# A change to a kernel

A Trainium2 kernel in Tile. Each change is traced through the code before it is run; then its result is given, and at the end why.

## The inputs

From the reference program:

~~~python
D_MODEL = 1024
BATCH = 1
SEQ = 256
DEPTH = 1
RMS_EPS = 1e-6
NEG_INF = -1e30
S5_WIDTH = D_MODEL // 2
S5_GROUP = 16
S5_GROUPS = S5_WIDTH // S5_GROUP
S5_STATE = 64
N_Q_HEADS = 16
N_KV_HEADS = 4
HEAD_DIM = 64
Q_PER_KV = N_Q_HEADS // N_KV_HEADS
WINDOW = 128
ATTN_BLOCK = 128
N_BUCKETS = 32
MAX_DISTANCE = 128
PEER_HEADS = 8
PEER_KEY_DIM = 128
N_SUB_KEYS = 128
N_EXPERTS = N_SUB_KEYS * N_SUB_KEYS
PEER_TOPK = 16
PEER_TOKEN_BLOCK = 128
Q_WIDTH = N_Q_HEADS * HEAD_DIM
KV_WIDTH = N_KV_HEADS * HEAD_DIM
GATE_WIDTH = 2 * D_MODEL
IN_WIDTH = S5_WIDTH + Q_WIDTH + 2 * KV_WIDTH + GATE_WIDTH
DEPTH_2 = 2
NSA_HEADS = 8
NSA_KV_GROUPS = 2
NSA_HEAD_DIM = 64
NSA_BRANCHES = 3
CMP_BLOCK = 32
CMP_STRIDE = 16
CMP_HIDDEN = 256
SEL_BLOCK = 64
N_SELECT = 16
N_LOCAL = 2
WINDOW_2 = 512
NSA_Q_CHUNK = 64
MLA_HEADS = 8
MLA_NOPE_DIM = 64
MLA_ROPE_DIM = 32
MLA_V_DIM = 64
Q_LORA_RANK = 256
KV_LORA_RANK = 128
D_FF = 4 * D_MODEL
ROPE_THETA = 10000.0
NORM_EPS = 1e-6
def setup_inputs(seed=0):
    out = dict(first_inputs(seed))
    for name, value in second_inputs(seed + 1).items():
        if name != "x":
            out[name + "_2"] = value
    return out
def setup_inputs(seed=0):
    import zlib
    import numpy as np
    out = dict(_drawn_inputs(seed))
    spreads = {}
    factors = {'ln1_g': 5.991,
     'b_gate': 8.0,
     's5_lambda_re': 64.0,
     's5_lambda_im': 3.126,
     's5_log_step': 3.26,
     's5_b_re': 4.4,
     's5_b_im': 4.4,
     's5_c_re': 4.396,
     's5_c_im': 4.386,
     'q_norm_g': 8.0,
     'k_norm_g': 8.0,
     'rel_bias_table': 4.192,
     'attn_sinks': 3.594,
     'ln2_g': 8.0,
     'peer_w_query': 3.226,
     'peer_sub_keys': 3.242,
     'peer_u': 3.562,
     'peer_v': 3.293,
     'cmp_pos_k_2': 7.139,
     'mla_q_norm_2': 7.682,
     'mla_kv_norm_2': 3.202,
     'nsa_out_norm_2': 17.093,
     'mla_out_norm_2': 16.419,
     'mlp_norm_2': 2.875}
    for name, (base, spread) in spreads.items():
        noise = np.random.default_rng([zlib.crc32(name.encode()), seed]).standard_normal(out[name].shape)
        drawn = base * np.exp(spread * noise) if base else spread * noise
        out[name] = __import__('jax').numpy.asarray(drawn.astype(out[name].dtype))
    for name, factor in factors.items():
        out[name] = (out[name] * factor).astype(out[name].dtype)
    return out
~~~

## The kernel

This version passes the check below. Parts that the changes do not touch are left out, as marked.

~~~python
import numpy as np
from contextlib import ExitStack
import concourse.bass as bass
import concourse.tile as tile
from concourse import mybir
F32 = mybir.dt.float32
F32R = mybir.dt.float32r
F16 = mybir.dt.float16
U32 = mybir.dt.uint32
AF = mybir.ActivationFunctionType
OP = mybir.AluOpType
AX = mybir.AxisListType
PSUM = bass.MemoryType.PSUM
DRAM = bass.MemoryType.DRAM
T = 256
# ... lines 16 to 22 left out
PU = 'vg vg gv'
PU1 = 'vg'
# ... lines 25 to 27 left out
P2 = 'vg'
P3 = 'v vg'
P5 = 'vg'
N_S = 3
# ... lines 32 to 41 left out
CT = 'ss'
# ... lines 43 to 46 left out
TO = (0,2)
KO = (2,3)
HOLD = 2
NS = 9
TAIL = 2
B1 = 'vg'
B2 = 'v g'
# ... lines 54 to 60 stand in the diff
AT2 = 0
# ... lines 62 to 70 stand in the diff
EARLY = 1
PV = 'gv vg'
PF2 = 'v g'
class Stream:
    def __init__(self, tc, raw, parts, n_raw, n_parts):
        self.nc = tc.nc
        self.raw, self.parts = raw, parts
# ... lines 78 to 81 left out
    def add(self, ap, width, lo):
        self.pieces.append((ap, width, lo))
    def _loads(self, most=None):
        free = self.n_split
        for j in range(self.n_get, self.n_split):
            if self.pieces[j][2] is None:
                free = j
                break
        while self.n_load < min(len(self.pieces), free + (most or self.R)):
            ap, w, _ = self.pieces[self.n_load]
# ... lines 92 to 95 left out
    def _split(self):
# ... lines 97 to 103 left out
        if lo_eng is None:
# ... lines 105 to 109 left out
        for c in range(0, w, n):
            x = slice(c, c + n)
            nc.scalar.copy(hi[:, x], src[:, x])
            eng = nc.vector if lo_eng[c // n % len(lo_eng)] == "v" else nc.gpsimd
            eng.tensor_tensor(out=lo[:, x], in0=src[:, x], in1=hi[:, x].bitcast(F32), op=OP.subtract)
# ... lines 115 to 121 left out
    def get(self, hold=False):
        if not hold:
            self.run_ahead()
        r = self.hl.pop(self.n_get)
        self.n_get += 1
        return r
class Background:
# ... lines 129 to 131 left out
    def add(self, gen):
        self.q.append(gen)
# ... lines 134 to 143 left out
    def step(self, n=1):
        for _ in range(n):
            while self.q and not self._next(self.q[0]):
                pass
# ... lines 148 to 150 left out
class Banks:
    def __init__(self, pool, *banks):
        self.pool, self.banks, self.n = pool, banks, 0
    def tile(self, shape, dt, name, tag=None):
        b = self.banks[self.n % len(self.banks)]
        self.n += 1
        return self.pool.tile(shape, dt, name=name, tag=f"bank{b}", bufs=1)
# ... lines 158 to 164 left out
class Kernel:
    def __init__(self, tc, a, out):
        self.tc, self.nc, self.a, self.out = tc, tc.nc, a, out
    def mm3(self, ps, wh, wl, xh, xl, first, last):
        t = self.nc.tensor
        t.matmul(ps, wh, xh, start=first, stop=False)
        t.matmul(ps, wh, xl, start=False, stop=False)
        t.matmul(ps, wl, xh, start=False, stop=last)
# ... lines 173 to 184 stand in the diff
                step()
    def gemm_n(self, widths, kt, k_per, xh, xl, evict, step=None, hold=0):
        t = self.nc.tensor
        left = len(widths) * (kt // k_per)
        for b, n in enumerate(widths):
# ... lines 190 to 208 stand in the diff
            for i in range(2):
                for h in held:
                    mm(i, *h)
                evict(b, i, ps[i][:, :n])
    def gemm_acc(self, ks, lhs, ps, evict, start=True, tail=TAIL):
        t = self.nc.tensor
        held = []
        def mm(i, k, w, first, last, half=(0, 1)):
            xh, xl = lhs(k)
            ts = slice(128 * i, 128 * i + 128)
            for n in half:
                ns = slice(512 * n, 512 * n + 512)
                t.matmul(ps[i][n], xh[:, ts], w[0][:, ns], start=first, stop=False)
                t.matmul(ps[i][n], xh[:, ts], w[1][:, ns], start=False, stop=False)
                t.matmul(ps[i][n], xl[:, ts], w[0][:, ns], start=False, stop=last)
        for j, k in enumerate(ks):
            w = self.S.get(hold=len(held) > 0)
            if j < len(ks) - tail:
                for i in range(2):
                    mm(i, k, w, j == 0, j == len(ks) - 1)
            else:
                held.append((j, k, w))
        for i in range(2):
            for n in range(2):
                for j, k, w in held:
                    mm(i, k, w, j == 0, j == len(ks) - 1, (n,))
                evict(n, i, ps[i][n])
    def banks(self, *banks):
        return Banks(self.psum, *banks)
    def tokens(self):
        return [self.stay.tile([128, 8, T], F32R, name=n, tag=n) for n in ("xh", "xl")]
    def row_half(self):
        return self.stay.tile([128, 512], F32, name="xr", tag="xr", bufs=XR)
    def acc4(self, *banks):
        b = self.banks(*banks)
# ... lines 244 to 258 stand in the diff
        with self.tc.high_priority():
            if scale is None:
                nc.vector.tensor_tensor(out=hs, in0=ps, in1=hs, op=OP.add)
            else:
                nc.vector.scalar_tensor_tensor(hs, ps, scale, hs, op0=OP.mult, op1=OP.add)
            if sums:
# ... lines 265 to 270 stand in the diff
        for k0 in range(0, n, 4):
            m = min(4, n - k0)
            ps = tp.tile([128, 4, 128], F32, name="tp", tag="tp")
            for k in range(m):
                x = src[:, (k0 + k) * 128:(k0 + k + 1) * 128]
                if rev is None:
                    self.nc.tensor.transpose(ps[:, k], x, self.ident)
# ... lines 278 to 284 stand in the diff
                                     op0=OP.add, op1=OP.add)
        out = v[:, 1:2] if out is None else out
        self.power(out, v[:, 0:1])
        return out
    def norm_h(self, i, gain, xh, xl, tp):
        with self.tc.high_priority():
            self.scaled_t(i, gain, xh, xl, tp, self.rstd(i))
    def gained(self, i, gain, xh, xl, tp):
        with self.tc.high_priority():
            self.scaled_t(i, gain, xh, xl, tp, None)
    def scaled_t(self, i, gain, xh, xl, tp, r):
        for b in range(2):
            xr = self.row_half()
            ns = slice(512 * b, 512 * b + 512)
            x, g = self.h[:, i, ns], gain[:, ns]
            if r is not None:
                self.nc.vector.scalar_tensor_tensor(xr, x, r, g, op0=OP.mult, op1=OP.mult)
            else:
# ... lines 303 to 309 stand in the diff
        nc.vector.tensor_copy(x, self.rstd(i).to_broadcast([128, 128]))
        ps = tp.tile([128, 4, 128], F32, name="tp", tag="tp")
        nc.tensor.transpose(ps[:, 0], x, self.ident)
        nc.scalar.copy(out[:, 128 * i:128 * i + 128], ps[:, 0])
    def rms(self, x, gain, out):
        nc = self.nc
        n = x.shape[-1]
        v = self.small.tile([128, 4], F32, name="nx", tag="nx", bufs=4)
        nc.scalar.activation(out, x, AF.Square, accum_out=v[:, 0:1])
        nc.vector.tensor_scalar(v[:, 1:2], v[:, 0:1], 1.0 / n, 1e-6, op0=OP.mult, op1=OP.add)
        self.power(v[:, 2:3], v[:, 1:2])
        nc.vector.scalar_tensor_tensor(out, x, v[:, 2:3], gain, op0=OP.mult, op1=OP.mult)
    def next_gain(self, name):
        self.gain = self.bcast(self.const, self.a[name], D, "gain")
# ... lines 324 to 327 left out
    def build(self):
        tc, nc, a = self.tc, self.nc, self.a
        with ExitStack() as ctx:
            self.const = ctx.enter_context(tc.tile_pool(name="const", bufs=1))
# ... lines 332 to 334 left out
            self.stay = ctx.enter_context(tc.tile_pool(name="stay", bufs=1))
            self.psum = ctx.enter_context(tc.tile_pool(name="psum", bufs=1, space=PSUM))
            self.dram = ctx.enter_context(tc.tile_pool(name="dram", bufs=1, space=DRAM))
            self.S = Stream(tc, raw, parts, N_RAW, N_PARTS)
            self.plan()
            self.mhalf = self.const.tile([128, 1], F32, name="mhalf")
            nc.vector.memset(self.mhalf, -0.5)
# ... lines 342 to 351 left out
    def load_const(self, name, shape, pool=None, ap=None, tag=None):
        t = (pool or self.const).tile(shape, F32, name=name, tag=tag or name)
        self.nc.sync.dma_start(t, self.a[name] if ap is None else ap)
        return t
    def plan(self):
        S, a = self.S, self.a
        def add(name, lo, width=1024, first=0):
            w = a[name]
# ... lines 360 to 368 stand in the diff
        add("w_out", B3)
        add("peer_w_query", B4, first=FG)
        for i in range(128):
            p = (PU1 if i < NU1 else PU).split()
            S.add(a["peer_u"][i], 1024, p[i % len(p)])
        pv = a["peer_v"].rearrange("(p i) d -> p (i d)", i=128)
        for i in range(128):
            S.add(pv[:, i * 1024:(i + 1) * 1024], 1024, PV.split()[i % len(PV.split())])
        for l in range(2):
# ... lines 378 to 380 left out
            S.add(a[f"w_kv_up_{l}"], 1024, LK)
            add(f"w_in_q_{l}", P2)
            add(f"w_in_k_{l}", P3, 768)
            for n in "kv":
                add(f"cmp_w1_{n}_{l}", None)
# ... lines 386 to 388 left out
    def block1(self):
        tc, nc, a = self.tc, self.nc, self.a
        with ExitStack() as ctx:
            w = ctx.enter_context(tc.tile_pool(name="b1", bufs=1))
            b = self.banks
            self.acc, self.tp, self.sc, self.op = b(0, 1, 2), b(6, 7), b(3, 4), b(5)
# ... lines 395 to 397 left out
    def mixers(self, w):
        tc, nc, a, tp = self.tc, self.nc, self.a, self.tp
        if EARLY == 0:
            self.S.run_ahead()
        if EARLY == 1:
            self.S._loads(1)
        s5p = w.tile([128, 560], F32, name="s5p", tag="S", bufs=N_S)
# ... lines 405 to 409 left out
        oh = w.tile([33, 384], F32, name="oh", tag="P", bufs=2)
        nc.sync.dma_start(oh, a["bucket"])
        self.S.run_ahead()
        s5c = w.tile([128, 1028], F32, name="s5c")
        nc.sync.dma_start(s5c, a["s5p"][:, 560:1588])
        self.vecs = self.load_const("vecs", [128, 16])
# ... lines 416 to 439 stand in the diff
        nc.vector.tensor_scalar(hb, self.vecs, 0.5, None, op0=OP.mult)
        at = Background(tc)
        at.add(self.attn1(w, t))
        cnt = [0]
        def step():
            cnt[0] += 1
# ... lines 446 to 452 stand in the diff
        gl = [w.tile([128, 4, T], F32R, name=f"gl{n}", tag="bu", bufs=2) for n in range(2)]
        sb = w.tile([128, 4, T], F32, name="sb", tag="kd")
        def glu(m, ps):
            if m < 4:
                nc.scalar.activation(sb[:, m], ps, AF.Tanh, scale=0.5)
                return
            m -= 4
            z = w.tile([128, T], F32, name="z", tag="z", bufs=2)
            nc.vector.scalar_tensor_tensor(z, sb[:, m], 1.0, ps, op0=OP.add, op1=OP.mult)
            nc.scalar.activation(gl[0][:, m], z, AF.Copy, scale=0.5)
            nc.vector.scalar_tensor_tensor(gl[1][:, m], z, 0.5, gl[0][:, m].bitcast(F32), op0=OP.mult, op1=OP.subtract)
        self.gemm_t(4, 4, self.y[0], self.y[1], glu, step=lambda: at.step(AT2))
        self.gemm_t(4, 4, gl[0], gl[1], lambda m, ps: nc.vector.scalar_tensor_tensor(
            gates[:, m], gates[:, m], 1.0, ps, op0=OP.add, op1=OP.mult), step=lambda: at.step(AT3))
        at.drain()
        ah, al = self.tokens()
        for i in range(2):
            self.transposed_parts(t.o[:, i], i, ah, al, tp, self.rev)
        mh = w.tile([128, 8, T], F32R, name="mh", tag="bias")
        ml = w.tile([128, 8, T], F32R, name="ml", tag="qtok")
        def mix(m, ps):
# ... lines 474 to 476 left out
            nc.scalar.copy(mh[:, m], z)
            nc.gpsimd.tensor_tensor(out=ml[:, m], in0=z, in1=mh[:, m].bitcast(F32), op=OP.subtract)
        self.gemm_t(8, 8, ah, al, mix)
        return mh, ml
    def reduce_angle(self, w, r, ang, tmp):
# ... lines 482 to 484 left out
        c2 = float(np.float16(2 * np.pi - c1))
        c3 = 2 * np.pi - c1 - c2
        v.tensor_scalar(tmp, ang, float(1 / (2 * np.pi)), magic, op0=OP.mult, op1=OP.add)
        v.tensor_scalar(tmp, tmp, magic, None, op0=OP.subtract)
        for c, src in ((c1, ang), (c2, r), (c3, r)):
            v.scalar_tensor_tensor(r, tmp, -c, src, op0=OP.mult, op1=OP.add)
    def s5_tables(self, w, p, pc, nlist):
# ... lines 492 to 495 left out
        cre, cim = pc[:, 0:512], pc[:, 512:1024]
# ... lines 497 to 506 left out
        v.tensor_tensor(out=t0, in0=r, in1=th_hi.bitcast(F32), op=OP.subtract)
        n = 25
        big = w.tile([128, 5, 16, n], F32, name="bigang", tag="gates")
        ang, rr, kk, lo, sh = [big[:, i] for i in range(5)]
        nb = nlist.unsqueeze(1).to_broadcast([128, 16, n])
        v.tensor_tensor(out=ang, in0=th_hi.bitcast(F32).unsqueeze(2).to_broadcast([128, 16, n]), in1=nb, op=OP.mult)
        v.tensor_tensor(out=lo, in0=t0.unsqueeze(2).to_broadcast([128, 16, n]), in1=nb, op=OP.mult)
        flat = lambda x: x.rearrange("p a b -> p (a b)")
        self.reduce_angle(w, flat(rr), flat(ang), flat(kk))
# ... lines 516 to 524 left out
        yield
# ... lines 526 to 538 left out
        tt(t0, t0, t1, OP.subtract)
        tt(ci, t0, rden, OP.mult)
        bw = w.tile([128, 2, 16, 16], F32, name="bw", tag="P", bufs=2)
        bx = w.tile([128, 2, 16, 2, 16], F32, name="bx", tag="s5x", bufs=2)
        nc.gpsimd.memset(bx, 0.0)
        b3 = lambda x: x.rearrange("p (j c) -> p j c", c=16)
        crb = cr.unsqueeze(2).to_broadcast([128, 16, 16])
        cib = ci.unsqueeze(2).to_broadcast([128, 16, 16])
        for part, (x, z, op) in enumerate(((br, bi, OP.subtract), (bi, br, OP.add))):
            tt(bw[:, 0], b3(x), crb, OP.mult)
            tt(bw[:, 1], b3(z), cib, OP.mult)
            for g in range(2):
                q = slice(64 * g, 64 * g + 64)
                tt(bx[q, part, :, g], bw[q, 0], bw[q, 1], op)
        yield
        bb = self.bb = w.tile([128, 2, 4, 128], F32, name="bb")
        for part in range(2):
            ps = self.tp.tile([128, 4, 128], F32, name="tp", tag="tp")
            for t in range(4):
                nc.tensor.transpose(ps[:, t], bx[:, part, 4 * t:4 * t + 4].rearrange("p j g c -> p (j g c)"), self.ident)
            nc.scalar.copy(bb[:, part], ps)
        cn = self.cn = w.tile([128, 16, 32], F32, name="cn")
        c4 = lambda x: x.rearrange("p (j c) -> p j c", c=32)
        self.cre, self.cim = c4(cre), c4(cim)
        nc.gpsimd.tensor_scalar(cn, c4(cim), -1.0, None, op0=OP.mult)
    def s5_scan(self, w, p, uT):
        nc = self.nc
        v, g, s, te = nc.vector, nc.gpsimd, nc.scalar, nc.tensor
        dsk = p[:, 1024:1028]
        ec, es = self.ec, self.es
        for x in range(8):
            t, j0, n0 = x // 2, 2 * (x % 2), 2 * (x % 4)
            js = slice(2 * x, 2 * x + 2)
            tc, ts = [w.tile([128, 2, 8, 16], F32, name=n, tag=n, bufs=2) for n in ("tabc", "tabs")]
            t1, t2 = [w.tile([128, 2, 8, 16], F32, name=f"tt{n}", tag="z", bufs=2) for n in range(2)]
            e = [g if c == 'g' else v for c in TABE]
            fc, fs = [z[:, js, 0:16].unsqueeze(2).to_broadcast([128, 2, 8, 16]) for z in (ec, es)]
            gc, gs = [z[:, js, 16:24].unsqueeze(3).to_broadcast([128, 2, 8, 16]) for z in (ec, es)]
            e[0].tensor_tensor(out=tc, in0=fc, in1=gc, op=OP.mult)
            e[1].tensor_tensor(out=t1, in0=fs, in1=gs, op=OP.mult)
            e[2].tensor_tensor(out=tc, in0=tc, in1=t1, op=OP.subtract)
# ... lines 580 to 606 stand in the diff
                    v.tensor_tensor_scan(out=dst[:, j, 0], data0=mg(j), data1=src[:, j, 0], initial=0.0,
                                         op0=OP.mult, op1=OP.add)
            yield
            ini = w.tile([128, 6, 2], F32, name="ini", tag="ini", bufs=2)
            er, ei = re[:, :, 0, 127], im[:, :, 0, 127]
            c128, s128 = ec[:, js, 24], es[:, js, 24]
            v.tensor_tensor(out=ini[:, 0], in0=er, in1=c128, op=OP.mult)
            v.tensor_tensor(out=ini[:, 1], in0=ei, in1=s128, op=OP.mult)
            v.tensor_tensor(out=ini[:, 2], in0=er, in1=s128, op=OP.mult)
            v.tensor_tensor(out=ini[:, 3], in0=ei, in1=c128, op=OP.mult)
            v.tensor_tensor(out=ini[:, 4], in0=ini[:, 0], in1=ini[:, 1], op=OP.subtract)
            v.tensor_tensor(out=ini[:, 5], in0=ini[:, 2], in1=ini[:, 3], op=OP.add)
            for j in range(2):
                for src, dst, c in ((q1, re, 4), (q3, im, 5)):
# ... lines 621 to 639 stand in the diff
        y = self.y = [w.tile([128, 4, T], F32R, name=f"y{n}", tag="s5x", bufs=2) for n in range(2)]
        s.activation(uT, uT, AF.Gelu)
        s.copy(y[0], uT)
        v.tensor_tensor(out=y[1], in0=uT, in1=y[0].bitcast(F32), op=OP.subtract)
        yield
    def bias_vec(self, w, tab, oh):
        nc = self.nc
        ps = self.sc.tile([16, 384], F32, name="sc", tag="sc")
        nc.tensor.matmul(ps, tab, oh, start=True, stop=True)
# ... lines 649 to 653 left out
    def attn1_setup(self, w):
        nc, a = self.nc, self.a
        class Att:
            pass
        t = Att()
        bc = lambda name, n: w.tile([128, n], F32, name=name)
        t.gq, t.gk, t.sink = bc("gq", 64), bc("gk", 64), bc("sink", 16)
# ... lines 661 to 666 stand in the diff
        sq = w.tile([128, 2, 8, 64], F32, name="sq", tag="kd")
        t.sq = [sq[:, i] for i in range(2)]
        t.ss = w.tile([128, 2, 20], F32, name="ssq")
        t.r = w.tile([128, 2, 20], F32, name="rq")
        def evict(b, i, ps):
            p = ps.rearrange("p (h c) -> p h c", c=64)
            sq = t.sq[i]
            if b < 2:
                x = t.q[:, i, 8 * b:8 * b + 8]
                n, o = 8, t.ss[:, i, 8 * b:8 * b + 8]
                nc.scalar.copy(x, p)
            else:
                x = t.k[:, i]
# ... lines 680 to 686 stand in the diff
    def attn1(self, w, t):
        nc = self.nc
        v, g, s, te = nc.vector, nc.gpsimd, nc.scalar, nc.tensor
        kd = w.tile([128, 2, 4, 2, 64], F32, name="kd", tag="kd")
# ... lines 691 to 711 stand in the diff
            ps = self.tp.tile([128, 4, 128], F32, name="tp", tag="tp")
            for k in range(4):
                te.transpose(ps[:, k], kd[:, i, k].rearrange("p a b -> p (a b)"), self.ident)
            s.copy(kT[:, :, ts], ps)
            for b in range(2):
                ps = self.tp.tile([128, 4, 128], F32, name="tp", tag="tp")
                for k in range(4):
                    h = 8 * b + 2 * k
                    te.matmul(ps[:, k], t.q[:, i, h:h + 2].rearrange("p a b -> p (a b)"), self.rev, start=True, stop=True)
                (s.copy if b else v.tensor_copy)(qT[:, 4 * b:4 * b + 4, ts], ps)
            yield
# ... lines 723 to 728 left out
        def scores(u):
# ... lines 730 to 732 left out
            S = w.tile([128, 4, 256], F32, name="S", tag="S", bufs=N_S)
            st[u] = S
            for half in range(2):
                rows = slice(64 * half, 64 * half + 64)
                ps = self.sc.tile([128, 2, 256], F32, name="sc", tag="sc")
                for x in range(2):
                    h = 4 * kv + 2 * x + half
                    te.matmul(ps[:, x, :n], qT[rows, h // 2, i * 128:i * 128 + 128], kT[rows, kv, :n],
                              start=True, stop=True)
                for x in range(2):
                    h = 4 * kv + 2 * x + half
                    v.tensor_tensor_reduce(out=S[:, 2 * x + half, :n], in0=ps[:, x, :n], in1=self.bias[:, h, b0:],
                                           scale=1.0, scalar=-3e38, op0=OP.add, op1=OP.max,
                                           accum_out=t.nm[:, i, h:h + 1])
            hs = slice(4 * kv, 4 * kv + 4)
            v.scalar_tensor_tensor(t.nm[:, i, hs], t.nm[:, i, hs], -1.0, t.sink[:, hs], op0=OP.mult, op1=OP.min)
            for x in range(4):
                h = 4 * kv + x
                s.activation(S[:, x, :n], S[:, x, :n], AF.Exp, bias=t.nm[:, i, h:h + 1], scale=1.0,
                             accum_out=t.sum[:, i, h:h + 1])
        def transposes(u):
            i, kv = units[u]
            P = w.tile([128, 2, 4, 128], F32, name="P", tag="P", bufs=2)
            for c in range(i + 1):
                ps = self.tp.tile([128, 4, 128], F32, name="tp", tag="tp")
                for x in range(4):
                    te.transpose(ps[:, x], st[u][:, x, c * 128:c * 128 + 128], self.ident)
                (s.copy if PC[c] == 's' else v.tensor_copy)(P[:, c], ps)
            st[u] = P
        def values(u):
# ... lines 763 to 765 left out
            for x in range(4):
                for c in range(i + 1):
                    te.matmul(t.ops[:, 4 * (kv % 2) + x], st[u][:, c, x], t.v[:, c, kv], start=c == 0, stop=c == i)
            if kv % 2:
                b = kv // 2
                hs = slice(8 * b, 8 * b + 8)
# ... lines 772 to 776 left out
                v.tensor_tensor(out=t.o[:, i, 512 * b:512 * b + 512].rearrange("p (h c) -> p h c", c=64),
                                in0=t.ops, in1=d.unsqueeze(2).to_broadcast([128, 8, 64]), op=OP.mult)
        for u in range(len(units) + 3):
# ... lines 780 to 785 left out
            yield
    def peer(self):
        tc, nc, a = self.tc, self.nc, self.a
        v, g, s, te = nc.vector, nc.gpsimd, nc.scalar, nc.tensor
        self.bg = Background(tc, LATE)
        with ExitStack() as outer:
# ... lines 792 to 796 left out
            def scratch(shape, dt=F32):
                n = int(np.prod(shape[1:]))
# ... lines 799 to 802 left out
                if len(shape) == 2:
                    return x
                names = "abcd"[:len(shape) - 1]
                kw = {c: d for c, d in zip(names, shape[1:])}
                return x.rearrange(f"p ({' '.join(names)}) -> p {' '.join(names)}", **kw)
            with ExitStack() as ctx:
                w = ctx.enter_context(tc.tile_pool(name="pu", bufs=1))
                self.acc, tp, gp = self.banks(0, 1, 2), self.banks(7, 6), self.banks(3, 4)
                xh, xl = self.tokens()
                for i in range(2):
                    self.norm_h(i, self.gain, xh, xl, tp)
# ... lines 814 to 818 left out
                v.tensor_copy(io4, iota.unsqueeze(2).to_broadcast([128, 128, 4]))
                qT = scratch([128, 8, T])
                self.gemm_t(8, 8, xh, xl, lambda m, ps: s.copy(qT[:, m], ps))
                ids = [w.tile([128, T], F16, name=n) for n in ("i1", "i2", "gh", "gl")]
                self.bg.add(self.topk(w, tp, scratch, qT, sk, iota, ids))
                done = {"t": 0, "c": 0, "q": 0, "oh": {}}
                spare = self.const.tile([128, 4, 128, 4], F16, name="spare", tag="gain")
                def onehots(q):
                    ts = slice(4 * q, 4 * q + 4)
                    b = lambda x: x[:, ts].unsqueeze(1).to_broadcast([128, 128, 4])
                    oh = self.stay.tile([128, 2, 128, 4], F16, name="oh", tag="xr", bufs=XR)
# ... lines 830 to 835 left out
                def quad(q):
# ... lines 837 to 843 left out
                    for t in range(4):
                        te.matmul(ps[:, t], A[:, :, t], Bh[:, :, t], start=True, stop=False)
                        te.matmul(ps[:, t], A[:, :, t], Bl[:, :, t], start=False, stop=True)
# ... lines 847 to 854 left out
                def evict(m, ps):
                    t = done["t"]
                    if t:
                        tmp = w.tile([128, T], F32, name="gt", tag="gt", bufs=2)
                        s.activation(tmp[:, :t], ps[:, :t], AF.Gelu)
                        v.tensor_tensor(out=store[:, m, :t], in0=tmp[:, :t], in1=store[:, m, :t], op=OP.mult)
# ... lines 861 to 863 left out
                def step():
                    c = done["c"]
                    self.bg.step(STEP(c))
                    if c >= FIRST - 6:
                        self.bg.drain()
                    want = (T // 4 * (c - FIRST)) // (127 - FIRST)
                    while done["q"] < min(want, T // 4):
                        quad(done["q"])
                self.gemm_t(128, 8, xh, xl, evict, step=step)
                while done["q"] < T // 4:
                    quad(done["q"])
            with ExitStack() as ctx:
# ... lines 876 to 879 left out
                def split(c):
                    wh = w.tile([128, T], F32R, name="wh", tag="wh", bufs=3)
                    wl = w.tile([128, T], F32R, name="wl", tag="wl", bufs=3)
                    s.copy(wh, store[:, c])
                    v.tensor_tensor(out=wl, in0=store[:, c], in1=wh.bitcast(F32), op=OP.subtract)
                    parts[c] = wh, wl
# ... lines 886 to 893 left out
    def topk(self, w, tp, scratch, qT, sk, iota, ids):
        nc = self.nc
        v, g, s, te = nc.vector, nc.gpsimd, nc.scalar, nc.tensor
        sc = scratch([128, 2, 8, 128])
        vals, idx = scratch([128, 8, 2, 16]), scratch([128, 8, 2, 16], U32)
        rest = scratch([128, 2, 128])
        cand, crest = scratch([128, 2, 256]), scratch([128, 2, 256])
        best, pos = scratch([128, 8, 16]), scratch([128, 8, 16], U32)
        pu = scratch([128, 2, 128], U32)
# ... lines 903 to 907 left out
        v.tensor_copy(io16, iota[:, 0:16].unsqueeze(2).to_broadcast([128, 16, 8]))
# ... lines 909 to 917 left out
        for i in range(2):
            ts = slice(128 * i, 128 * i + 128)
            for hg in range(2):
                for k in range(2):
                    ps = tp.tile([128, 4, 128], F32, name="tp", tag="tp")
                    rows = slice(64 * k, 64 * k + 64)
                    for x in range(4):
                        h = 4 * hg + x
                        te.matmul(ps[:, x], qT[rows, h, ts], sk[rows, h], start=True, stop=True)
                    s.copy(sc[:, k, 4 * hg:4 * hg + 4], ps)
                yield
            for h in range(8):
                for k in range(2):
                    top16(sc[:, k, h], rest[:, k], vals[:, h, k], idx[:, h, k])
                    yield
                c = cand[:, h % 2]
                g.tensor_tensor(out=c.rearrange("p (a b) -> p a b", b=16),
                                in0=vals[:, h, 0].unsqueeze(2).to_broadcast([128, 16, 16]),
                                in1=vals[:, h, 1].unsqueeze(1).to_broadcast([128, 16, 16]), op=OP.add)
                top16(c, crest[:, h % 2], best[:, h], pos[:, h])
                yield
            v.tensor_copy(idf.rearrange("p k j h -> p h k j"), idx)
            p = pos.rearrange("p h k -> p (h k)")
            v.tensor_scalar(pu[:, 0], p, 4, None, op0=OP.logical_shift_right)
# ... lines 942 to 944 left out
            yield
            for k in range(2):
                v.tensor_tensor(out=eq, in0=pf[:, k].unsqueeze(1).to_broadcast([128, 16, 16, 8]),
                                in1=io16.unsqueeze(2).to_broadcast([128, 16, 16, 8]), op=OP.is_equal)
                v.tensor_tensor(out=eq, in0=eq, in1=idf[:, k].unsqueeze(2).to_broadcast([128, 16, 16, 8]), op=OP.mult)
                yield
# ... lines 951 to 953 left out
                yield
            e = e3[:, 2].rearrange("p (h s) -> p h s", s=16)
            v.tensor_tensor(out=e, in0=best, in1=best[:, :, 0:1].to_broadcast([128, 8, 16]), op=OP.subtract)
# ... lines 957 to 959 left out
            v.tensor_tensor(out=e, in0=e, in1=sm[:, 1].unsqueeze(2).to_broadcast([128, 8, 16]), op=OP.mult)
            yield
            ps = tp.tile([128, 4, 128], F32, name="tp", tag="tp")
            for k in range(3):
                te.transpose(ps[:, k], e3[:, k], self.ident)
            v.tensor_copy(ids[0][:, ts], ps[:, 0])
            v.tensor_copy(ids[1][:, ts], ps[:, 1])
            v.tensor_scalar(ids[2][:, ts], ps[:, 2], 1024.0, None, op0=OP.mult)
            v.scalar_tensor_tensor(ids[3][:, ts], ps[:, 2], 1024.0, ids[2][:, ts], op0=OP.mult, op1=OP.subtract)
            yield
# ... lines 970 to 972 left out
    def rope(self, w, x, dim, tab, outs):
        nc = self.nc
        h, n = dim // 2, x.shape[1]
# ... lines 976 to 979 left out
        b = lambda k: tab[:, k].unsqueeze(1).unsqueeze(1).to_broadcast([128, n, 2, h])
        nc.vector.tensor_tensor(out=xc, in0=x4, in1=b(0), op=OP.mult)
        nc.vector.tensor_tensor(out=xs, in0=x4, in1=b(1), op=OP.mult)
        for e, o in zip((nc.vector, nc.gpsimd), outs):
            e.tensor_tensor(out=o[:, :, 0:h], in0=xc[:, :, 0], in1=xs[:, :, 1], op=OP.subtract)
# ... lines 985 to 990 left out
    def attention2(self, l):
        tc, nc, a = self.tc, self.nc, self.a
        v, g, s, te = nc.vector, nc.gpsimd, nc.scalar, nc.tensor
        with ExitStack() as ctx:
            w = ctx.enter_context(tc.tile_pool(name=f"l{l}", bufs=1))
            self.acc, tp, sc, op = [self.banks(*b) for b in (((0, 1, 2), (4, 5), (6, 7), (3,)),
                                                             ((6, 7, 3), (5, 4), (0, 1), (2,)))[l]]
            xh, xl = self.tokens()
# ... lines 999 to 1001 left out
            for i in range(2):
                self.gained(i, self.gain, xh, xl, tp)
# ... lines 1004 to 1012 left out
            kd = w.tile([128, 2, 6, 2, 64], F32, name="kd")
# ... lines 1014 to 1020 left out
            def latents(b, i, ps):
# ... lines 1022 to 1024 left out
                self.rope(w, ps[:, 408:440].unsqueeze(1), 32, rope_b[:, i], [pe])
                g.tensor_copy(mk[:, i, :, 64:96], pe.to_broadcast([128, 8, 32]))
                self.rms(ccq[:, i, 0:256], g_lat[:, 0:256], cxr[i][:, 0:256])
                self.rms(ccq[:, i, 256:384], g_lat[:, 256:384], cxr[i][:, 256:384])
            def vals(b, i, ps):
# ... lines 1030 to 1032 left out
                s.activation(vd[:, i], p[:, 4:6].unsqueeze(2).to_broadcast([128, 2, 2, 64]), AF.Copy, scale=r)
            def keys(b, i, ps):
                self.rope(w, ps.rearrange("p (n d) -> p n d", d=64), 64, rope_a[:, i],
                          [kd[:, i, :, 0], kd[:, i, :, 1]])
            def queries(b, i, ps):
                self.rope(w, ps.rearrange("p (n d) -> p n d", d=64), 64, rope_a[:, i], [qt[:, i]])
            def q_up(b, i, ps):
                p = ps.rearrange("p (n d) -> p n d", d=96)
                hs = slice(4 * b, 4 * b + 4)
                s.copy(mq[:, i, hs, 0:64], p[:, :, 0:64])
                self.rope(w, p[:, :, 64:96], 32, self.rope_b[:, i], [mq[:, i, hs, 64:96]])
            def kv_up(b, i, ps):
                p = ps.rearrange("p (n d) -> p n d", d=128)
                hs = slice(4 * b, 4 * b + 4)
                s.copy(mk[:, i, hs, 0:64], p[:, :, 0:64])
                s.copy(mv[:, i, hs], p[:, :, 64:128])
            ch = w.tile([128, 3, T], F32R, name="ch")
            cl = w.tile([128, 3, T], F32R, name="cl")
            self.gemm_n([440], 8, 2, xh, xl, latents)
            self.gemm_n([384], 8, 2, xh, xl, vals)
# ... lines 1053 to 1055 left out
            w2 = {n: misc[:, 328 + 256 * j:584 + 256 * j].rearrange("p (h d c) -> p h d c", h=2, d=2)
                  for j, n in enumerate("kv")}
            pos = {n: misc[:, 840 + 16 * j:856 + 16 * j] for j, n in enumerate("kv")}
# ... lines 1059 to 1061 left out
            for i in range(2):
                self.transposed_parts(cxr[i], i, ch, cl, tp)
            self.gemm_n([384, 384], 2, 2, ch[:, 0:2], cl[:, 0:2], q_up)
            wh, wl = self.S.get()
            for i in range(2):
                x1, x2 = [c[:, 2, 128 * i:128 * i + 128] for c in (ch, cl)]
                for b in range(2):
                    ps = self.acc.tile([128, 512], F32, name="acc", tag="acc")
                    n = slice(512 * b, 512 * b + 512)
                    te.matmul(ps, x1, wh[:, n], start=True, stop=False)
                    te.matmul(ps, x1, wl[:, n], start=False, stop=False)
                    te.matmul(ps, x2, wh[:, n], start=False, stop=True)
# ... lines 1074 to 1079 left out
            halves = (slice(0, 64), slice(64, 128))
# ... lines 1081 to 1083 left out
            def mla_t(i, b, n):
                src, dst = ((mq, mT[:, 0]), (mk, mT[:, 1]))[n]
                ps = tp.tile([128, 4, 128], F32, name="tp", tag="tp")
                for k in range(4):
                    te.transpose(ps[0:96, k], src[:, i, 4 * b + k], self.ident)
                (s.copy if MT[n] == 's' else v.tensor_copy)(dst[0:96, 4 * b:4 * b + 4, 128 * i:128 * i + 128], ps[0:96])
            def cmp_t(i):
                ts = slice(128 * i, 128 * i + 128)
                ps = tp.tile([128, 4, 128], F32, name="tp", tag="tp")
# ... lines 1093 to 1101 left out
                ps = tp.tile([128, 4, 128], F32, name="tp", tag="tp")
# ... lines 1103 to 1107 left out
                ps = tp.tile([128, 4, 128], F32, name="tp", tag="tp")
# ... lines 1109 to 1113 left out
            sums = w.tile([128, 24, 2], F32, name="sums")
# ... lines 1115 to 1138 left out
                ps = tp.tile([128, 2, 32], F32, name="tp", tag="tp")
# ... lines 1140 to 1162 left out
            def cmp_branch(i):
                ts = slice(128 * i, 128 * i + 128)
                S = w.tile([128, 8, 16], F32, name="Sc", tag="Sc", bufs=2)
# ... lines 1166 to 1180 left out
                ps = tp.tile([128, 128], F32, name="tp", tag="tp")
# ... lines 1182 to 1192 left out
            def scores(u):
                br, i, b = u
                n = 128 * (i + 1)
                S = w.tile([128, 4, 256], F32, name="S", tag="S", bufs=3)
                st[u] = S
                ts = slice(128 * i, 128 * i + 128)
                for x in range(2):
                    ps = sc.tile([128, 2, 256], F32, name="sc", tag="sc")
# ... lines 1201 to 1218 left out
                    ps = tp.tile([128, 4, 128], F32, name="tp", tag="tp")
# ... lines 1220 to 1317 left out
    def mlp(self, l):
        tc, nc = self.tc, self.nc
        v, s = nc.vector, nc.scalar
        with ExitStack() as ctx:
# ... lines 1322 to 1324 left out
            with ExitStack() as c1:
                self.acc, tp = (self.banks(6, 7, 3), self.banks(4, 5)) if l == 0 else (self.banks(0, 1, 2), self.banks(5, 4))
                xh, xl = self.tokens()
                row = w.tile([128, T], F32, name="row")
# ... lines 1329 to 1335 left out
                def evict(m, ps):
# ... lines 1337 to 1479 left out
~~~

## The check

Each version is built for the chip and then run in the instruction-level simulator with its race detector on. The run must end, and the outputs must be finite and agree with the reference within bounds. A version can fail by a data race, a semaphore race, a deadlock, NaN or inf, wrong values, a read of memory that it has not written, or a refusal by the build. The simulator fills memory that was never written with NaN and refuses most reads of bytes that still belong to an earlier tile. Tile gives a tile its slot at its first write; tiles of one tag take their slots in the order in which the code first writes them, while other ready work may be reordered; a deadlock over slots is found when the kernel is built. The race detector takes semaphore waits and drains, with what follows from them, as order. Queue order serves between TensorE's matmuls and transposes, except in the row-tile case below; on another engine it does not order a compute instruction's write after an earlier compute instruction's read, whatever the distance. It also counts as data races, when nothing orders them, two engines on one PSUM bank and 32-partition quadrant, reads included; two matmuls from different row tiles of one tiling mode into one bank and quadrant; and two Pool instructions in which different Q7 cores both read or both write the same 16 partitions, the cores being counted from each operand's start partition. A wait on an engine's compute instruction covers its earlier compute instructions. Most reads of SBUF or PSUM bytes last written under another tensor's name are refused, padding included.

## Change 1, to the kernel above

~~~diff
--- before.py
+++ after.py
@@ -54,7 +54,6 @@
 B3 = 'v g'
 B4 = 'v g'
 TABE = 'vvvvg'
-ROTE = 'gvgvvgv'
 PC = 'vs'
 AT0 = 2
 AT1 = 1
@@ -62,9 +61,6 @@
 AT3 = 0
 Q1 = 2
 Q2 = 2
-A1 = 'v vg'
-A2 = 'v'
-A3 = 'g v'
 A4 = 'g'
 CUT = 2
 XR = 4
@@ -173,12 +169,13 @@
     def gemm_t(self, n_sub, kt, xh, xl, evict, m_per=None, pool=None, step=None):
         m_per = m_per or 8 // kt
         for s in range(n_sub):
-            wh, wl = self.S.get()
-            wh = wh.rearrange("p (k m c) -> p k m c", k=kt, c=128)
-            wl = wl.rearrange("p (k m c) -> p k m c", k=kt, c=128)
+            wh, wl = [x and x.rearrange("p (k m c) -> p k m c", k=kt, c=128) for x in self.S.get()]
             for m in range(m_per):
                 ps = self.acc.tile([128, T], F32, name="acc", tag="acc")
                 for k in range(kt):
+                    if wl is None:
+                        self.nc.tensor.matmul(ps, wh[:, k, m], xh[:, k], start=k == 0, stop=k == kt - 1)
+                        continue
                     self.mm3(ps, wh[:, k, m], wl[:, k, m], xh[:, k], xl[:, k], k == 0, k == kt - 1)
                 evict(s * m_per + m, ps)
             if step:
@@ -190,19 +187,24 @@
             ps = [self.acc.tile([128, 512], F32, name="acc", tag="acc") for _ in range(2)]
             held = []
             def mm(i, k, wh, wl):
-                x1, x2 = xh[:, k, i * 128:(i + 1) * 128], xl[:, k, i * 128:(i + 1) * 128]
-                o = ps[i][:, :n]
+                ts = slice(i * 128, (i + 1) * 128)
+                o, x1 = ps[i][:, :n], xh[:, k, ts]
+                if wl is None:
+                    t.matmul(o, x1, wh, start=k == 0, stop=k == kt - 1)
+                    return
+                x2 = xl[:, k, ts]
                 t.matmul(o, x1, wh, start=k == 0, stop=False)
                 t.matmul(o, x1, wl, start=False, stop=False)
                 t.matmul(o, x2, wh, start=False, stop=k == kt - 1)
             for k0 in range(0, kt, k_per):
-                wh, wl = [x.rearrange("p (k c) -> p k c", c=n) for x in self.S.get(hold=len(held) > 0)]
+                w = [x and x.rearrange("p (k c) -> p k c", c=n) for x in self.S.get(hold=len(held) > 0)]
                 for kk in range(k_per):
+                    wk = [x and x[:, kk] for x in w]
                     if left <= hold:
-                        held.append((k0 + kk, wh[:, kk], wl[:, kk]))
+                        held.append((k0 + kk, *wk))
                         continue
                     for i in range(2):
-                        mm(i, k0 + kk, wh[:, kk], wl[:, kk])
+                        mm(i, k0 + kk, *wk)
                 left -= 1
                 if step:
                     step()
@@ -244,15 +246,6 @@
         return [[b.tile([128, 512], F32, name="acc4") for n in range(2)] for i in range(2)]
     def power(self, out, v):
         self.nc.gpsimd.tensor_tensor(out=out, in0=v, in1=self.mhalf, op=OP.pow)
-    def rsqrt(self, w, y, x):
-        v = self.nc.vector
-        tmp = w.tile(list(x.shape), F32, name="newton")
-        v.tensor_scalar(y.bitcast(U32), x.bitcast(U32), 1, None, op0=OP.logical_shift_right)
-        v.tensor_scalar(y.bitcast(U32), y.bitcast(U32), -1.0, float(0x5f3759df), op0=OP.mult, op1=OP.add)
-        for _ in range(4):
-            v.tensor_tensor(out=tmp, in0=y, in1=y, op=OP.mult)
-            v.scalar_tensor_tensor(tmp, tmp, -0.5, x, op0=OP.mult, op1=OP.mult)
-            v.scalar_tensor_tensor(y, tmp, 1.5, y, op0=OP.add, op1=OP.mult)
     def residual(self, b, i, ps, sums=True, scale=None):
         nc = self.nc
         hs = self.h[:, i, b * 512:(b + 1) * 512]
@@ -265,6 +258,8 @@
                 nc.scalar.activation(ps, hs, AF.Square, scale=1.0 / 32, accum_out=self.hss[:, i, b:b + 1])
     def split_t(self, ps, xh, xl):
         self.nc.scalar.copy(xh, ps)
+        if xl is None:
+            return
         self.nc.vector.tensor_tensor(out=xl, in0=ps, in1=xh.bitcast(F32), op=OP.subtract)
     def transposed_parts(self, src, i, xh, xl, tp, rev=None):
         n = src.shape[-1] // 128
@@ -278,7 +273,7 @@
                 else:
                     self.nc.tensor.matmul(ps[:, k], x, rev, start=True, stop=True)
             ts = slice(128 * i, 128 * i + 128)
-            self.split_t(ps[:, :m], xh[:, k0:k0 + m, ts], xl[:, k0:k0 + m, ts])
+            self.split_t(ps[:, :m], xh[:, k0:k0 + m, ts], xl and xl[:, k0:k0 + m, ts])
     def rstd(self, i, out=None):
         v = self.small.tile([128, 2], F32, name="nv", tag="nv", bufs=4)
         self.nc.vector.tensor_scalar(v[:, 0:1], self.hss[:, i, 0:1], self.hss[:, i, 1:2], 1e-6,
@@ -303,7 +298,7 @@
                 e = self.nc.gpsimd if XG[2 * i + b] == 'g' else self.nc.vector
                 e.tensor_tensor(out=xr, in0=x, in1=g, op=OP.mult)
             ks = slice(4 * b, 4 * b + 4)
-            self.transposed_parts(xr, i, xh[:, ks], xl[:, ks], tp)
+            self.transposed_parts(xr, i, xh[:, ks], xl and xl[:, ks], tp)
     def rstd_row(self, out, i, tp, work):
         nc = self.nc
         x = work.tile([128, 128], F32, name="rb", tag="rb")
@@ -360,9 +355,9 @@
             lo = lo.split() if lo else [None]
             for i in range(w.shape[0]):
                 S.add(w[i], width, "g" if i < first else lo[i % len(lo)])
-        add("w_in_u", A1)
-        add("w_in_qkv", A2)
-        add("w_in_g", A3)
+        add("w_in_u", None)
+        add("w_in_qkv", None)
+        add("w_in_g", None)
         add("s5_w_glu", A4)
         add("w_s5_branch", B1)
         add("w_attn_branch", B2)
@@ -416,24 +411,24 @@
         self.rev = self.load_const("rev", [128, 128], w)
         self.rope_a = self.load_const("rope_a", [128, 2, 2, 32])
         self.rope_b = self.load_const("rope_b", [128, 2, 2, 16])
-        xh, xl = self.tokens()
+        xt = self.stay.tile([128, 8, T], F32, name="xt", tag="xh")
         junk = self.sc.tile([128, 512], F32, name="sc", tag="sc")
         for i in range(2):
             for b in range(2):
                 nc.scalar.activation(junk, self.h[:, i, 512 * b:512 * b + 512], AF.Square, scale=1.0 / 32,
                                      accum_out=self.hss[:, i, b:b + 1])
-            self.norm_h(i, self.gain, xh, xl, tp)
+            self.norm_h(i, self.gain, xt, None, tp)
         self.next_gain("ln2_g")
         bvec = self.bias_vec(w, tab, oh)
         uT = w.tile([128, 4, T], F32, name="uT")
         s5 = Background(tc)
         s5.add(self.s5_tables(w, s5p, s5c, nlist))
-        self.gemm_t(4, 8, xh, xl, lambda m, ps: nc.scalar.copy(uT[:, m], ps), step=s5.step)
+        self.gemm_t(4, 8, xt, None, lambda m, ps: nc.scalar.copy(uT[:, m], ps), step=s5.step)
         s5.drain()
         self.bias = w.tile([128, 16, 256], F32, name="bias", tag="bias")
         s5.add(self.s5_scan(w, s5c, uT))
         t = self.attn1_setup(w)
-        self.gemm_n([512] * 3, 8, 2, xh, xl, t.evict, step=lambda: s5.step(Q1))
+        self.gemm_n([512] * 3, 8, 2, xt, None, t.evict, step=lambda: s5.step(Q1))
         nc.sync.dma_start(self.bias, bass.AP(tensor=bvec.tensor, offset=bvec.offset, ap=[[1, 128], [384, 16], [1, 256]]))
         gates = w.tile([128, 16, T], F32, name="gates", tag="gates")
         hb = w.tile([128, 16], F32, name="hb")
@@ -446,7 +441,7 @@
             s5.step(Q2)
             if cnt[0] >= AT0 and cnt[0] % AT1 == 0:
                 at.step()
-        self.gemm_t(16, 8, xh, xl,
+        self.gemm_t(16, 8, xt, None,
                     lambda m, ps: nc.scalar.activation(gates[:, m], ps, AF.Tanh, bias=hb[:, m:m + 1], scale=0.5),
                     step=step)
         s5.drain()
@@ -580,27 +575,27 @@
             e[3].tensor_tensor(out=ts, in0=fc, in1=gs, op=OP.mult)
             e[4].tensor_tensor(out=t2, in0=fs, in1=gc, op=OP.mult)
             v.scalar_tensor_tensor(ts, ts, -1.0, t2, op0=OP.mult, op1=OP.subtract)
-            bu = w.tile([128, 2, 2, T], F32, name="bu", tag="bu", bufs=2)
-            for j in range(2):
-                ps = self.sc.tile([128, 2, T], F32, name="sc", tag="sc")
-                for part in range(2):
+            ps = [self.sc.tile([128, 2, T], F32, name="sc", tag="sc") for _ in range(2)]
+            for part in range(2):
+                for j in range(2):
                     rows = slice(32 * (j0 + j), 32 * (j0 + j) + 32)
-                    te.matmul(ps[:, part], self.bb[rows, part, t], uT[rows, t], start=True, stop=True)
-                s.copy(bu[:, j], ps)
+                    p = (part + j) % 2
+                    te.matmul(ps[p][:, j], self.bb[rows, p, t], uT[rows, t], start=True, stop=True)
             yield
             cb, sb = [x.rearrange("p j a b -> p j (a b)").unsqueeze(2).to_broadcast([128, 2, 2, 128]) for x in (tc, ts)]
             q = w.tile([128, 3, 2, 2, 128], F32, name="s5x", tag="s5x", bufs=2)
             q1, q2, q3 = [q[:, i] for i in range(3)]
+            re, im = [x.rearrange("p j (u t) -> p j u t", u=2) for x in ps]
+            v.tensor_tensor(out=q1, in0=re, in1=cb, op=OP.mult)
+            v.tensor_tensor(out=q2, in0=im, in1=sb, op=OP.mult)
+            v.tensor_tensor(out=q3, in0=im, in1=cb, op=OP.mult)
+            v.tensor_tensor(out=q1, in0=q1, in1=q2, op=OP.subtract)
+            v.tensor_tensor(out=q2, in0=re, in1=sb, op=OP.mult)
+            yield
+            v.tensor_tensor(out=q3, in0=q3, in1=q2, op=OP.add)
+            bu = w.tile([128, 2, 2, T], F32, name="bu", tag="bu", bufs=2)
             b4v = bu.rearrange("p j c (u t) -> p c j u t", u=2)
             re, im = b4v[:, 0], b4v[:, 1]
-            f = [g if c == 'g' else v for c in ROTE]
-            v.tensor_tensor(out=q1, in0=re, in1=cb, op=OP.mult)
-            f[0].tensor_tensor(out=q2, in0=im, in1=sb, op=OP.mult)
-            f[1].tensor_tensor(out=q3, in0=im, in1=cb, op=OP.mult)
-            v.tensor_tensor(out=q1, in0=q1, in1=q2, op=OP.subtract)
-            f[2].tensor_tensor(out=q2, in0=re, in1=sb, op=OP.mult)
-            yield
-            v.tensor_tensor(out=q3, in0=q3, in1=q2, op=OP.add)
             mg = lambda j: self.mag[:, 2 * x + j:2 * x + j + 1].to_broadcast([128, 128])
             for j in range(2):
                 for src, dst in ((q1, re), (q3, im)):
@@ -621,19 +616,18 @@
                     v.tensor_tensor_scan(out=dst[:, j, 1], data0=mg(j), data1=src[:, j, 1],
                                          initial=ini[:, c, j:j + 1], op0=OP.mult, op1=OP.add)
             yield
-            f[3].tensor_tensor(out=q2, in0=im, in1=sb, op=OP.mult)
-            f[4].tensor_tensor(out=q1, in0=re, in1=cb, op=OP.mult)
-            f[5].tensor_tensor(out=q3, in0=re, in1=sb, op=OP.mult)
-            f[6].tensor_tensor(out=im, in0=im, in1=cb, op=OP.mult)
+            v.tensor_tensor(out=q2, in0=im, in1=sb, op=OP.mult)
+            v.tensor_tensor(out=q1, in0=re, in1=cb, op=OP.mult)
+            v.tensor_tensor(out=q3, in0=re, in1=sb, op=OP.mult)
+            v.tensor_tensor(out=im, in0=im, in1=cb, op=OP.mult)
             yield
             if j0 == 0:
                 yps = self.tp.tile([128, T], F32, name="tp", tag="tp")
-            for j in range(2):
-                jj = 2 * x + j
-                r = 32 * (j0 + j)
-                terms = ((self.cre[:, jj], q1), (self.cre[:, jj], q2), (self.cim[:, jj], q3), (self.cn[:, jj], im))
-                for i, (c, z) in enumerate(terms):
-                    te.matmul(yps[r:r + 32].rearrange("p (u t) -> p u t", u=2), c, z[:, j], start=i == 0, stop=i == 3)
+            for i, (c, z) in enumerate(((self.cre, q2), (self.cre, q1), (self.cim, q3), (self.cn, im))):
+                for j in range(2):
+                    r = 32 * (j0 + j)
+                    te.matmul(yps[r:r + 32].rearrange("p (u t) -> p u t", u=2), c[:, 2 * x + j], z[:, j],
+                              start=i == 0, stop=i == 3)
             if j0:
                 v.scalar_tensor_tensor(uT[:, t], uT[:, t], dsk[:, t:t + 1], yps, op0=OP.mult, op1=OP.add)
             yield
@@ -661,6 +655,7 @@
         for dst, name, n in ((t.gq, "q_norm_g", 64), (t.gk, "k_norm_g", 64), (t.sink, "attn_sinks", 16)):
             nc.sync.dma_start(dst, bass.AP(tensor=a[name].tensor, offset=a[name].offset, ap=[[0, 128], [1, n]]))
         nc.vector.tensor_scalar(t.sink, t.sink, -1.0, None, op0=OP.mult)
+        nc.vector.tensor_tensor(out=t.gk, in0=t.gk, in1=t.gq, op=OP.mult)
         t.q = w.tile([128, 2, 16, 64], F32, name="qtok", tag="qtok")
         t.k = w.tile([128, 2, 4, 64], F32, name="ktok")
         t.v = w.tile([128, 2, 4, 64], F32, name="vtok")
@@ -680,7 +675,7 @@
                 n, o = 4, t.ss[:, i, 16:20]
                 nc.scalar.copy(x, p[:, 0:4])
                 nc.scalar.copy(t.v[:, i], p[:, 4:8])
-            nc.gpsimd.tensor_tensor(out=sq[:, :n], in0=x, in1=x, op=OP.mult)
+            nc.scalar.activation(sq[:, :n], p[:, :n], AF.Square)
             nc.vector.tensor_reduce(out=o, in_=sq[:, :n], axis=AX.X, op=OP.add)
         t.evict = evict
         return t
@@ -691,21 +686,19 @@
         qT = w.tile([128, 8, T], F32, name="qT", tag="qT")
         kT = w.tile([128, 4, T], F32, name="kT")
         v.tensor_scalar(t.ss, t.ss, 1.0 / 64, 1e-6, op0=OP.mult, op1=OP.add)
-        self.rsqrt(w, t.r, t.ss)
+        g.tensor_tensor(out=t.r, in0=t.ss, in1=self.mhalf.unsqueeze(1).to_broadcast([128, 2, 20]), op=OP.pow)
         v.tensor_scalar(t.r[:, :, 0:16], t.r[:, :, 0:16], 0.125, None, op0=OP.mult)
         yield
         for i in range(2):
             kr = t.r[:, i, 16:20].unsqueeze(2).to_broadcast([128, 4, 64])
             gk = t.gk.unsqueeze(1).to_broadcast([128, 4, 64])
             v.tensor_tensor(out=t.k[:, i], in0=t.k[:, i], in1=kr, op=OP.mult)
-            for d in range(2):
-                v.tensor_tensor(out=kd[:, i, :, d], in0=t.k[:, i], in1=gk, op=OP.mult)
+            v.tensor_tensor(out=kd[:, i, :, 0], in0=t.k[:, i], in1=gk, op=OP.mult)
+            s.copy(kd[:, i, :, 1], kd[:, i, :, 0])
             for b in range(2):
                 q = t.q[:, i, 8 * b:8 * b + 8]
                 rq = t.r[:, i, 8 * b:8 * b + 8].unsqueeze(2).to_broadcast([128, 8, 64])
-                gq = t.gq.unsqueeze(1).to_broadcast([128, 8, 64])
                 v.tensor_tensor(out=q, in0=q, in1=rq, op=OP.mult)
-                g.tensor_tensor(out=q, in0=q, in1=gq, op=OP.mult)
             yield
         for i in range(2):
             ts = slice(i * 128, i * 128 + 128)
~~~

### Trace

1. The hunks, in the diff's order.
- Constants `ROTE`, `A1`, `A2`, `A3` and the method `rsqrt` are removed.
- `gemm_t`, `gemm_n`: one matmul per k when `wl is None`; `acc` banks 0, 1, 2.
- `split_t`, `transposed_parts`, `scaled_t`: `xl` may be None; `tp` banks 6, 7.
- `plan`: `w_in_u`, `w_in_qkv`, `w_in_g` enter the stream with `lo=None`.
- `mixers`: `xt` [128,8,256] F32 on tag "xh" replaces `xh, xl` in three gemms.
- `s5_scan`, first part: two `sc` tiles (banks 3, 4), one per part; VectorE reads them directly; `bu` is allocated later.
- `s5_scan`, second part: rotations all on VectorE; `yps` matmuls reordered, term outer, j inner.
- `attn1_setup`: `gk *= gq`; the square moves to ScalarE, reading PSUM.
- `attn1`: GpSimd `pow` replaces `rsqrt`; `kd[..., 1]` is a ScalarE copy; the `gq` multiply goes.

2. Unsplit weights. `_loads` sets `free = j` at the first piece from `n_get` with `lo` None, and loads stay below `free + R`, so the piece in use keeps its raw slot. `get` runs ahead before `n_get += 1`, when the matmuls of the previous piece are already traced. What `_split` returns for `lo_eng is None`, and its dtype, is in lines left out. The truth value of an access pattern in `x and x.rearrange` is builder behaviour that the printed lines do not decide. Flags: `start=k == 0, stop=k == kt - 1`, k = 0..7, one group per `acc` tile; the first matmul clears and the rest add.

3. `xt`. Is every byte written before the first gemm? `scaled_t` runs b = 0, 1 with `ks` = 0:4, 4:8, and `norm_h` runs i = 0, 1 with `ts` = 0:128, 128:256; `scalar.copy(xh, ps)` covers all 8×256 columns. Size is 8 KiB per partition, the same as the old `xh`. The next tile on tag "xh" is `ah`, first written after `at.drain()`, and the last reader of `xt` is the gates gemm, which needs nothing from `ah`. The removed `xl` subtraction took a VectorE read of `tp` with it; ScalarE is now the only reader of that bank, and the slot is released after it.

4. The new `ps` pair. `self.sc` is `b(3, 4)` and `Banks.tile` alternates, so `ps[0]` and `ps[1]` fall on different banks. Each tile is 2×256×4 = 2048 bytes, exactly one bank. The operands are `self.bb[rows, p, t]`, [32,128], and `uT[rows, t]`, [32,256]: K = 32, M = 128. The Trainium skill, "TensorE: Matmul & The Clock Gate", states that the row tile follows the start partition of the operands. The output spans all four quadrants.

5. The loop by hand, x = 0 (t = 0, j0 = 0), with `p = (part + j) % 2`:
- part 0, j 0: rows 0:32, `ps[0][:, 0]`
- part 0, j 1: rows 32:64, `ps[1][:, 1]`
- part 1, j 0: rows 0:32, `ps[1][:, 0]`
- part 1, j 1: rows 32:64, `ps[0][:, 1]`

For x = 1 (j0 = 2) the rows are 64:96, 96:128, 64:96, 96:128 with the same tiles; x = 4 repeats x = 0 with t = 2, and x = 7 repeats x = 1 with t = 3. The old code gave each j its own tile, so both matmuls into a bank came from one row tile. Now the bank of `ps[1]` takes row tile 32 and then row tile 0, back to back, and the bank of `ps[0]` takes row tile 0 and then row tile 32.

6. Does anything order the second matmul before the third? Both are TensorE instructions writing disjoint columns of one tile. Tile gives such a pair queue order only, and the check does not accept queue order across row tiles. The third matmul may wait for `bb[:, 1]`, but that ScalarE copy was made in `s5_tables` and follows from no matmul of this group. The slot wait for `ps[1]` sits on the second matmul, the first write, and covers only the earlier tile. No reader of `ps` runs between the second and the third, since `s.copy(bu[:, j], ps)` is gone and the VectorE reads need both j. The swap by `p` separates matmuls 1 and 2, and 3 and 4, but puts 2 and 3 on one bank. The Trainium skill, "PSUM — Partial Sum Buffer", states that different row tiles cannot use one bank at the same time and that software must synchronise them. Two K = 32 matmuls from different row tiles meet in one bank and the same quadrants with no wait: a data race from x = 0 on.

7. Slots of banks 3, 4 across the `yield`. Each x has 5 yields; the first has number 5x+1. `gemm_n` makes 12 steps of Q1 = 2, 24 yields, using only `acc`. In the gates gemm, call c ends at yield 24+2c; x = 5 pauses at 26 (c = 1, no `at.step`), x = 7 at 36 (c = 6). `at.step` starts at c = 2, so c = 6 is its fifth step, the transposes for i = 1 on `tp`. By the printed yields `scores` takes `sc` from c = 7, after the last reads of `ps` are traced. The readers need only `tc`, `ts` and an "s5x" slot, so no cycle forms.

8. VectorE reads. Each `tensor_tensor` has one PSUM input (`re` or `im`) and one SBUF input (`cb` or `sb`), which is legal. `ps[0]` holds part 0 for both j as `p j (u t)`, matching the old `b4v[:, 0]`. `start=True` clears written-bits and leaves data, and nothing accumulates in these tiles.

9. `bu`. Its first writer is now the scan: `dst[:, j, 0]` for both j and both of `re`, `im`, then `dst[:, j, 1]`. `er, ei` read `[:, :, 0, 127]` after the first scans, and the rotations read the whole after the second. Every read has its writer under the name `bu`.

10. `yps`. Two groups are now open together, at r = 0, 32 (even x) or 64, 96 (odd x), each M = 32, K = 128. They share one row tile and lie in different quadrants, and a start clears only the quadrants it writes. The four terms are the same, with q1 and q2 swapped under one `cre`; the sum is unchanged.

11. Attention edits. `gk·gq` on the keys gives the same q·k product, and the DMAs of both precede the multiply as tracked dependencies. `activation(sq[:, :n], p[:, :n], Square)` reads the bank on ScalarE beside the copies, so no second engine touches it; for b = 2, `p[:, :4]` is the keys. The `pow` has SBUF operands only, all from partition 0, shapes [128,2,20], with `t.ss` fully written by the six evicts. The copy of `kd[:, i, :, 0]` follows its VectorE write through a Tile semaphore.

12. Weighing. Steps 3 and 7 to 11 close. Step 2 leaves the unseen return of `_split` and the truth test open, a possible build refusal that no printed line establishes. Step 6 holds on every schedule and is reached in the first scan trip, during the qkv gemm, before any output is compared. The forecast is a data race on the PSUM bank of `ps[1]` between the matmuls of row tiles 32 and 0.

Verdict before the run: it fails with a data race (chance of passing: 10 in 100).

### Result

The version failed with a data race.

~~~text
PsumBankConflict: PSUM bank conflict (core 0): PE WRITE(sc_319) and the earlier PE WRITE(sc_319) both use PSUM bank 3, partitions 0-31, and nothing orders them: the earlier instruction is PE instruction #63 and engine PE is only synchronized with PE instructions through #56. PSUM collision: two Tensor Engine matmuls from different row tiles (stationary operands at SBUF partitions 32 and 0, tiling mode 32x128) write the same PSUM bank quadrant (partitions 0-127 and 0-127) without ordering. The PE array runs different row tiles of one tiling mode concurrently; on trn2 this is NRT error 1004 (PSUM_COLLISION) at 4 or more fp32 columns per matmul and silently wrong sums at 1-2 columns.
Prior Instruction I-321 :  PE Matmult wait:S[Activation_49]>=17 out=[dt.float32@sc_319_set+256:[[512, 128], [1, 256]]] in=[dt.float32@uT_167_set+32768:[[1024, 32], [1, 256]], dt.float32@bb_258_set+33280:[[1024, 32], [1, 128]]] start_tensor_calc=True stop_tensor_calc=True tile_size=(32, 128) tile_position=(32, 0) 
Current Instruction I-322 :  PE Matmult out=[dt.float32@sc_319_set:[[512, 128], [1, 256]]] in=[dt.float32@uT_167_set:[[1024, 32], [1, 256]], dt.float32@bb_258_set+512:[[1024, 32], [1, 128]]] start_tensor_calc=True stop_tensor_calc=True tile_size=(32, 128) tile_position=(0, 0)  update:S[PE_49]+=3
~~~

## Trying a fix

Step 6 found it: `sc_319` is `ps[1]`, on bank 3; I-321 (PE #63) is the second matmul, row tile 32, I-322 the third, row tile 0, with PE synchronized only through #56. A repair must give each bank one row tile: one tile per j.

~~~diff
--- before.py
+++ after.py
@@ -580,16 +580,17 @@
                 for j in range(2):
                     rows = slice(32 * (j0 + j), 32 * (j0 + j) + 32)
-                    p = (part + j) % 2
-                    te.matmul(ps[p][:, j], self.bb[rows, p, t], uT[rows, t], start=True, stop=True)
+                    te.matmul(ps[j][:, part], self.bb[rows, part, t], uT[rows, t], start=True, stop=True)
             yield
             cb, sb = [x.rearrange("p j a b -> p j (a b)").unsqueeze(2).to_broadcast([128, 2, 2, 128]) for x in (tc, ts)]
             q = w.tile([128, 3, 2, 2, 128], F32, name="s5x", tag="s5x", bufs=2)
             q1, q2, q3 = [q[:, i] for i in range(3)]
-            re, im = [x.rearrange("p j (u t) -> p j u t", u=2) for x in ps]
-            v.tensor_tensor(out=q1, in0=re, in1=cb, op=OP.mult)
-            v.tensor_tensor(out=q2, in0=im, in1=sb, op=OP.mult)
-            v.tensor_tensor(out=q3, in0=im, in1=cb, op=OP.mult)
-            v.tensor_tensor(out=q1, in0=q1, in1=q2, op=OP.subtract)
-            v.tensor_tensor(out=q2, in0=re, in1=sb, op=OP.mult)
+            for j in range(2):
+                re, im = [ps[j][:, part].rearrange("p (u t) -> p u t", u=2) for part in range(2)]
+                cj, sj = [z[:, j].rearrange("p a b -> p (a b)").unsqueeze(1).to_broadcast([128, 2, 128]) for z in (tc, ts)]
+                v.tensor_tensor(out=q1[:, j], in0=re, in1=cj, op=OP.mult)
+                v.tensor_tensor(out=q2[:, j], in0=im, in1=sj, op=OP.mult)
+                v.tensor_tensor(out=q3[:, j], in0=im, in1=cj, op=OP.mult)
+                v.tensor_tensor(out=q1[:, j], in0=q1[:, j], in1=q2[:, j], op=OP.subtract)
+                v.tensor_tensor(out=q2[:, j], in0=re, in1=sj, op=OP.mult)
             yield
             v.tensor_tensor(out=q3, in0=q3, in1=q2, op=OP.add)
~~~

Both matmuls into a bank now start at the same rows, so queue order serves, and the next trip's first write waits for the VectorE readers. Five reads become ten, one bank and one j each, with the same products. Tile sizes and counts stay. Each x has six yields, and steps of two never pause between the matmuls and these reads, so no new slot cycle arises. A fault hidden behind the first race is the remaining risk; passing is likely. Chance of passing: 86 in 100.

The patched version passed the check.

The run bears out one row tile per PSUM tile (over the trips a bank still takes two, with waits between); the patched version was not run on a chip. The patch cures the fault, giving up the one-tile-per-part layout. "A repair must give each bank one row tile": a wait between the row tiles would also serve. "Five reads become ten": four PSUM reads become eight; the fifth instruction, the subtraction, reads only `q1` and `q2`. Its pause argument likely holds; parts of `Background` are left out.

## Why change 1 failed

The deciding rule is in the message and in the Trainium skill, "PSUM — Partial Sum Buffer": different row tiles may not write one bank and quadrant at the same time, and software must order them. Both give error 1004 at 4 or more fp32 columns; these matmuls write 256, so a chip would be harmed too (not run). The original kernel was protected by one `sc` tile per j.

The trace in hindsight. Step 7 miscounts, and step 6 misplaces one possible wait; neither changes the forecast. Steps 5 and 6 decided the case. In step 6 the first reader of `bb[:, 1]` is the second matmul, since `p` is 1 for it too, so the third has no reason to wait for that copy; the message prints no wait on I-322. Step 2 rested on left-out lines of `_split`; the build accepted `x and ...`, which settles that doubt. Step 7 is false in its count: the printed code has 6 yields per x, so the first has number 6x+1, x = 5 reaches it in call c = 4 and x = 7 in c = 10, after `scores` begins at c = 7. Its conclusion still holds by the printed yields, because the writes and all reads of `ps` for one x fall in one `s5.step(2)` call, before that call's `at.step`. The "each" of step 8 fits the four instructions that read `ps`; the subtraction among them reads SBUF alone, which is legal too. Steps 3, 10 and 11 concern lines the patched version keeps, so its simulator run supports them.

To carry over. When matmuls that use only some of the PE array's rows, such as these with K = 32, are regrouped among PSUM tiles, list for each tile the start partitions of the operands that write it. Two row tiles of one tiling mode that write one bank and share a quadrant need a wait or an explicit drain between them, or separate tiles; interleaving their order does not separate them.
